# Column-accumulated modulation projection extended to narrower widths and used for more of the modulation groups, with new background rates

A Trainium2 kernel in Tile, reviewed for correctness before it was run.

## The reference

~~~python
import math
import jax, jax.numpy as jnp
from jax import lax
import numpy as np
D_MODEL = 1024
BATCH = 1
SEQ = 128
DEPTH = 2
DEC_BATCH = 1
DEC_SEQ = 256
PAST_LEN = 128
GRID_W = 64
D_FF = 2816
S5_WIDTH = 512
S5_GROUP = 16
S5_GROUPS = S5_WIDTH // S5_GROUP
S5_STATE = 64
CONV_WIDTH = 256
CONV_K = 31
SG_WIDTH = 256
SG_CHUNK = 128
SG_HEADS = 4
SG_HEAD_DIM = SG_WIDTH // SG_HEADS
N_BRANCH = 3
IN_COLS = S5_WIDTH + 2 * CONV_WIDTH + 2 * SG_WIDTH
N_MOD = 9
EPS = 1e-6
kernel_name = 'hybrid_s5_conv_sgmlp_diffusion_step'
def _rmsnorm(x, g):
    xf = x.astype(jnp.float32)
    y = xf * lax.rsqrt(jnp.mean(xf * xf, axis=-1, keepdims=True) + EPS)
    return (y * g.astype(jnp.float32)).astype(x.dtype)
def _layernorm(x, g, b):
    xf = x.astype(jnp.float32)
    mu = jnp.mean(xf, axis=-1, keepdims=True)
    var = jnp.mean(jnp.square(xf - mu), axis=-1, keepdims=True)
    y = (xf - mu) * lax.rsqrt(var + EPS)
    return (y * g.astype(jnp.float32) + b.astype(jnp.float32)).astype(x.dtype)
def _swiglu(h, w1, w2):
    g, u = jnp.split(h @ w1, 2, axis=-1)
    return (jax.nn.silu(g) * u) @ w2
def _cmul(ar, ai, br, bi):
    return ar * br - ai * bi, ar * bi + ai * br
def _ssm_combine(e1, e2):
    a1r, a1i, b1r, b1i = e1
    a2r, a2i, b2r, b2i = e2
    ar, ai = _cmul(a2r, a2i, a1r, a1i)
    br, bi = _cmul(a2r, a2i, b1r, b1i)
    return ar, ai, br + b2r, bi + b2i
def _s5_direction(u, a_re, a_im, log_dt, b_re, b_im, c_re, c_im, h0, reverse):
    f32 = jnp.float32
    a_re = a_re.astype(f32); a_im = a_im.astype(f32)
    b_re = b_re.astype(f32); b_im = b_im.astype(f32)
    c_re = c_re.astype(f32); c_im = c_im.astype(f32)
    dt = jnp.exp(log_dt.astype(f32))[:, None]
    mag = jnp.exp(a_re * dt)
    abar_r, abar_i = mag * jnp.cos(a_im * dt), mag * jnp.sin(a_im * dt)
    den = a_re * a_re + a_im * a_im
    nr, ni = abar_r - 1.0, abar_i
    qr = (nr * a_re + ni * a_im) / den
    qi = (ni * a_re - nr * a_im) / den
    bbar_r = qr[..., None] * b_re - qi[..., None] * b_im
    bbar_i = qr[..., None] * b_im + qi[..., None] * b_re
    bu_r = jnp.einsum('gph,blgh->blgp', bbar_r, u)
    bu_i = jnp.einsum('gph,blgh->blgp', bbar_i, u)
    first = -1 if reverse else 0
    ir, ii = _cmul(abar_r, abar_i, h0[..., 0].astype(f32), h0[..., 1].astype(f32))
    bu_r = bu_r.at[:, first].add(ir)
    bu_i = bu_i.at[:, first].add(ii)
    ar = jnp.broadcast_to(abar_r, bu_r.shape)
    ai = jnp.broadcast_to(abar_i, bu_i.shape)
    _, _, sr, si = lax.associative_scan(_ssm_combine, (ar, ai, bu_r, bu_i), reverse=reverse, axis=1)
    y = jnp.einsum('ghp,blgp->blgh', c_re, sr) - jnp.einsum('ghp,blgp->blgh', c_im, si)
    last = 0 if reverse else -1
    h_final = jnp.stack([sr[:, last], si[:, last]], axis=-1)
    return y, h_final
def _s5_branch(z, P, l, h0):
    bn, L, _ = z.shape
    zf = z.astype(jnp.float32)
    u = zf.reshape(bn, L, S5_GROUPS, S5_GROUP)
    ys, hs = [], []
    for d, rev in ((0, False), (1, True)):
        y, hT = _s5_direction(u, P['s5_a_re'][l, d], P['s5_a_im'][l, d], P['s5_log_dt'][l, d],
                              P['s5_b_re'][l, d], P['s5_b_im'][l, d],
                              P['s5_c_re'][l, d], P['s5_c_im'][l, d], h0[:, d], rev)
        ys.append(y)
        hs.append(hT)
    y = (ys[0] + ys[1]).reshape(bn, L, S5_WIDTH) + P['s5_d'][l].astype(jnp.float32) * zf
    y = jax.nn.gelu(y)
    y = y * jax.nn.sigmoid(y @ P['s5_w_glu'][l].astype(jnp.float32))
    return y.astype(z.dtype), jnp.stack(hs, axis=1)
def _conv_branch(z, P, l):
    a, b = jnp.split(z, 2, axis=-1)
    g = a * jax.nn.sigmoid(b)
    w = P['conv_w'][l].astype(g.dtype)[:, None, :]
    y = lax.conv_general_dilated(g, w, window_strides=(1,), padding=[(CONV_K // 2, CONV_K // 2)],
                                 dimension_numbers=('NWC', 'WIO', 'NWC'),
                                 feature_group_count=CONV_WIDTH)
    y = y + P['conv_b'][l]
    y = _layernorm(y, P['conv_ln_g'][l], P['conv_ln_b'][l])
    return jax.nn.silu(y)
def _sgmlp_branch(z, P, l):
    bn, L, _ = z.shape
    z = jax.nn.gelu(z)
    u, v = jnp.split(z, 2, axis=-1)
    v = _layernorm(v, P['sg_ln_g'][l], P['sg_ln_b'][l])
    v = v.reshape(bn, L // SG_CHUNK, SG_CHUNK, SG_HEADS, SG_HEAD_DIM)
    s = jnp.einsum('hqk,bnkhc->bnqhc', P['sg_w'][l], v) + P['sg_b'][l].T[None, None, :, :, None]
    return u * s.reshape(bn, L, SG_WIDTH)
def _mixer(h, P, l, h0):
    z = h @ P['w_in'][l]
    z_a, z_b, z_c = jnp.split(z, [S5_WIDTH, S5_WIDTH + 2 * CONV_WIDTH], axis=-1)
    y_a, h_final = _s5_branch(z_a, P, l, h0)
    y_b = _conv_branch(z_b, P, l)
    y_c = _sgmlp_branch(z_c, P, l)
    gates = jax.nn.sigmoid(h @ P['w_gate'][l] + P['b_gate'][l])
    g_a, g_b, g_c = jnp.split(gates, N_BRANCH, axis=-1)
    merged = (g_a * (y_a @ P['w_br_a'][l]) + g_b * (y_b @ P['w_br_b'][l])
              + g_c * (y_c @ P['w_br_c'][l]))
    return merged @ P['w_out'][l], h_final
def _layer(x, cond, P, l, h0):
    mod = (jax.nn.silu(cond) @ P['w_mod'][l] + P['b_mod'][l]).reshape(cond.shape[0], N_MOD, 1, D_MODEL)
    sh1, sc1, gt1, sh2, sc2, gt2, sh3, sc3, gt3 = [mod[:, i] for i in range(N_MOD)]
    h = _rmsnorm(x, P['norm_g'][l, 0]) * (1.0 + sc1) + sh1
    x = x + 0.5 * gt1 * _swiglu(h, P['ffn_w1'][l, 0], P['ffn_w2'][l, 0])
    h = _rmsnorm(x, P['norm_g'][l, 1]) * (1.0 + sc2) + sh2
    y, h_final = _mixer(h, P, l, h0)
    x = x + gt2 * y
    h = _rmsnorm(x, P['norm_g'][l, 2]) * (1.0 + sc3) + sh3
    x = x + 0.5 * gt3 * _swiglu(h, P['ffn_w1'][l, 1], P['ffn_w2'][l, 1])
    return x, h_final
def _grid_pos_embed(n_tokens, dim):
    rows = n_tokens // GRID_W
    rr, cc = jnp.meshgrid(jnp.arange(rows, dtype=jnp.float32), jnp.arange(GRID_W, dtype=jnp.float32), indexing='ij')
    quarter = dim // 4
    omega = 1.0 / (10000.0 ** (jnp.arange(quarter, dtype=jnp.float32) / quarter))
    def emb(p):
        ang = p.reshape(-1)[:, None] * omega[None, :]
        return jnp.concatenate([jnp.sin(ang), jnp.cos(ang)], axis=-1)
    return jnp.concatenate([emb(rr), emb(cc)], axis=-1)
def setup_inputs(seed: int = 0) -> dict:
    key = jax.random.key(seed)
    ks = jax.random.split(key, 40)
    f32 = jnp.float32
    def nrm(k, shape, s):
        return jax.random.normal(k, shape, f32) * s
    n_idx = jnp.arange(S5_STATE, dtype=f32)
    s5a = (DEPTH, 2, S5_GROUPS, S5_STATE)
    s5b = (DEPTH, 2, S5_GROUPS, S5_STATE, S5_GROUP)
    s5c = (DEPTH, 2, S5_GROUPS, S5_GROUP, S5_STATE)
    return {
        'x_prompt': nrm(ks[0], (BATCH, SEQ, D_MODEL), 1.0),
        'x_sample': nrm(ks[1], (DEC_BATCH, DEC_SEQ, D_MODEL), 1.0),
        'state_ssm': nrm(ks[2], (DEC_BATCH, DEPTH, 2, S5_GROUPS, S5_STATE, 2), 0.1),
        'c': nrm(ks[3], (DEC_BATCH, D_MODEL), 1.0),
        'c_ctx': nrm(ks[4], (D_MODEL,), 1.0),
        'w_mod': nrm(ks[5], (DEPTH, D_MODEL, N_MOD * D_MODEL), 0.5 * D_MODEL ** -0.5),
        'b_mod': nrm(ks[6], (DEPTH, N_MOD * D_MODEL), 0.02),
        'norm_g': 1.0 + nrm(ks[7], (DEPTH, 3, D_MODEL), 0.02),
        'ffn_w1': nrm(ks[8], (DEPTH, 2, D_MODEL, 2 * D_FF), D_MODEL ** -0.5),
        'ffn_w2': nrm(ks[9], (DEPTH, 2, D_FF, D_MODEL), D_FF ** -0.5),
        'w_in': nrm(ks[10], (DEPTH, D_MODEL, IN_COLS), D_MODEL ** -0.5),
        'w_gate': nrm(ks[11], (DEPTH, D_MODEL, N_BRANCH * D_MODEL), D_MODEL ** -0.5),
        'b_gate': nrm(ks[12], (DEPTH, N_BRANCH * D_MODEL), 0.02),
        's5_a_re': -0.5 + nrm(ks[13], s5a, 0.01),
        's5_a_im': math.pi * n_idx + nrm(ks[14], s5a, 0.01),
        's5_log_dt': jax.random.uniform(ks[15], (DEPTH, 2, S5_GROUPS), f32, math.log(1e-3), math.log(1e-1)),
        's5_b_re': nrm(ks[16], s5b, (2 * S5_GROUP) ** -0.5),
        's5_b_im': nrm(ks[17], s5b, (2 * S5_GROUP) ** -0.5),
        's5_c_re': nrm(ks[18], s5c, S5_STATE ** -0.5),
        's5_c_im': nrm(ks[19], s5c, S5_STATE ** -0.5),
        's5_d': nrm(ks[20], (DEPTH, S5_WIDTH), 1.0),
        's5_w_glu': nrm(ks[21], (DEPTH, S5_WIDTH, S5_WIDTH), S5_WIDTH ** -0.5),
        'w_br_a': nrm(ks[22], (DEPTH, S5_WIDTH, D_MODEL), S5_WIDTH ** -0.5),
        'conv_w': nrm(ks[23], (DEPTH, CONV_K, CONV_WIDTH), CONV_K ** -0.5),
        'conv_b': nrm(ks[24], (DEPTH, CONV_WIDTH), 0.02),
        'conv_ln_g': 1.0 + nrm(ks[25], (DEPTH, CONV_WIDTH), 0.02),
        'conv_ln_b': nrm(ks[26], (DEPTH, CONV_WIDTH), 0.02),
        'w_br_b': nrm(ks[27], (DEPTH, CONV_WIDTH, D_MODEL), CONV_WIDTH ** -0.5),
        'sg_ln_g': 1.0 + nrm(ks[28], (DEPTH, SG_WIDTH), 0.02),
        'sg_ln_b': nrm(ks[29], (DEPTH, SG_WIDTH), 0.02),
        'sg_w': nrm(ks[30], (DEPTH, SG_HEADS, SG_CHUNK, SG_CHUNK), SG_CHUNK ** -0.5),
        'sg_b': 1.0 + nrm(ks[31], (DEPTH, SG_HEADS, SG_CHUNK), 0.02),
        'w_br_c': nrm(ks[32], (DEPTH, SG_WIDTH, D_MODEL), SG_WIDTH ** -0.5),
        'w_out': nrm(ks[33], (DEPTH, D_MODEL, D_MODEL), D_MODEL ** -0.5),
        'final_g': 1.0 + nrm(ks[34], (D_MODEL,), 0.02),
    }
def reference(x_prompt, x_sample, state_ssm, c, c_ctx, w_mod, b_mod, norm_g, ffn_w1, ffn_w2,
              w_in, w_gate, b_gate, s5_a_re, s5_a_im, s5_log_dt, s5_b_re, s5_b_im, s5_c_re, s5_c_im,
              s5_d, s5_w_glu, w_br_a, conv_w, conv_b, conv_ln_g, conv_ln_b, w_br_b,
              sg_ln_g, sg_ln_b, sg_w, sg_b, w_br_c, w_out, final_g):
    P = dict(w_mod=w_mod, b_mod=b_mod, norm_g=norm_g, ffn_w1=ffn_w1, ffn_w2=ffn_w2,
             w_in=w_in, w_gate=w_gate, b_gate=b_gate, s5_a_re=s5_a_re, s5_a_im=s5_a_im,
             s5_log_dt=s5_log_dt, s5_b_re=s5_b_re, s5_b_im=s5_b_im, s5_c_re=s5_c_re, s5_c_im=s5_c_im,
             s5_d=s5_d, s5_w_glu=s5_w_glu, w_br_a=w_br_a, conv_w=conv_w, conv_b=conv_b,
             conv_ln_g=conv_ln_g, conv_ln_b=conv_ln_b, w_br_b=w_br_b, sg_ln_g=sg_ln_g,
             sg_ln_b=sg_ln_b, sg_w=sg_w, sg_b=sg_b, w_br_c=w_br_c, w_out=w_out)
    xc = x_prompt
    h_zero = jnp.zeros((x_prompt.shape[0], 2, S5_GROUPS, S5_STATE, 2), jnp.float32)
    ctx_states = []
    for l in range(DEPTH):
        xc, h_final = _layer(xc, c_ctx[None, :], P, l, h_zero)
        ctx_states.append(h_final)
    y_prompt = _rmsnorm(xc, final_g)
    new_state_ssm = jnp.stack(ctx_states, axis=1)
    xs = x_sample + _grid_pos_embed(x_sample.shape[1], D_MODEL).astype(x_sample.dtype)[None]
    for l in range(DEPTH):
        xs, _ = _layer(xs, c, P, l, state_ssm[:, l])
    y_sample = _rmsnorm(xs, final_g)
    return (y_prompt, y_sample, new_state_ssm)
_first_inputs = setup_inputs
def setup_inputs(seed=0):
    import zlib
    import numpy as np
    out = dict(_first_inputs(seed))
    spreads = {}
    factors = {'state_ssm': 7.45,
     'norm_g': 3.028,
     'b_gate': 8.0,
     's5_a_re': 4.46,
     's5_c_re': 5.996,
     's5_c_im': 6.057,
     'conv_b': 8.0,
     'conv_ln_g': 8.0,
     'conv_ln_b': 8.0,
     'sg_ln_g': 8.0,
     'sg_ln_b': 8.0,
     'sg_b': 8.0,
     'final_g': 2.823}
    for name, (base, spread) in spreads.items():
        noise = np.random.default_rng([zlib.crc32(name.encode()), seed]).standard_normal(out[name].shape)
        drawn = base * np.exp(spread * noise) if base else spread * noise
        out[name] = __import__('jax').numpy.asarray(drawn.astype(out[name].dtype))
    for name, factor in factors.items():
        out[name] = (out[name] * factor).astype(out[name].dtype)
    return out
_narrow_inputs = setup_inputs
def setup_inputs(seed=0):
    out = dict(_narrow_inputs(seed))
    wider = {'s5_a_re': 4.75,
     'conv_ln_g': 9.83,
     'conv_ln_b': 10.3,
     'sg_ln_g': 3.16,
     'sg_ln_b': 3.28,
     'sg_b': 3.29,
     'final_g': 3.14}
    for name, times in wider.items():
        mean = out[name].mean()
        out[name] = (mean + times * (out[name] - mean)).astype(out[name].dtype)
    return out
_drawn_inputs = setup_inputs
def setup_inputs(seed=0):
    import zlib
    import numpy as np
    out = dict(_drawn_inputs(seed))
    spreads = {}
    factors = {}
    for name, (base, spread) in spreads.items():
        noise = np.random.default_rng([zlib.crc32(name.encode()), seed]).standard_normal(out[name].shape)
        drawn = base * np.exp(spread * noise) if base else spread * noise
        out[name] = __import__('jax').numpy.asarray(drawn.astype(out[name].dtype))
    for name, factor in factors.items():
        out[name] = (out[name] * factor).astype(out[name].dtype)
    return out
~~~

## The kernel before

This version passed the check below.

Parts that the change does not touch are left out, as marked.

~~~python
import math
from collections import deque
from functools import partial
from contextlib import ExitStack, nullcontext
import concourse.bass as bass
import concourse.tile as tile
from concourse import mybir
from concourse._compat import with_exitstack
from concourse.masks import make_identity
F32 = mybir.dt.float32
F32R = mybir.dt.float32r
I32 = mybir.dt.int32
AF = mybir.ActivationFunctionType
ALU = mybir.AluOpType
PSUM = bass.MemoryType.PSUM
DRAM = bass.MemoryType.DRAM
P = 128
DEPTH = 2
D = 1024
KD = D // P
NCTX = 128
NLAT = 256
NT = NCTX + NLAT
NX = NT + 2
SEGS = ((0, 0, NCTX), (1, NCTX, NT))
GRID_W = 64
DFF = 2816
FT = DFF // P
CHUNKS = ((0, 8), (8, 16), (16, 22))
NMOD = 9
EPS = 1e-6
G = 32
H = 16
PS = 64
TC = 8
CC = NCTX // TC
CL = NLAT // TC
NCH = CC + CL
EC = CC + 1
EL = CL + 1
NE = EC + EL
CONV_K = 31
PADW = CONV_K // 2
CW = NT + 3 * PADW
CO = CW - 2 * PADW
WU = 1024
MG = 2048
TWO_PI = 2.0 * math.pi
GELU_A = 0.044715
GELU_S = 2.0 * math.sqrt(2.0 / math.pi)
@with_exitstack
def hybrid_step(ctx: ExitStack, tc: tile.TileContext, I, pos_r, pos_c, y_prompt, y_sample, new_state):
# ... lines 53 to 55 left out
    cst = ctx.enter_context(tc.tile_pool(name="cst", bufs=1))
    wrp = ctx.enter_context(tc.tile_pool(name="wrp", bufs=3))
    whp = ctx.enter_context(tc.tile_pool(name="whp", bufs=3))
    hp = ctx.enter_context(tc.tile_pool(name="hp", bufs=1))
    ap_ = ctx.enter_context(tc.tile_pool(name="ap", bufs=9))
    tp = ctx.enter_context(tc.tile_pool(name="tp", bufs=2))
    mx = ctx.enter_context(tc.tile_pool(name="mx", bufs=1))
    sp = ctx.enter_context(tc.tile_pool(name="sp", bufs=1))
    ps_mm = ctx.enter_context(tc.tile_pool(name="ps_mm", bufs=4, space=PSUM))
    ps_ax = ctx.enter_context(tc.tile_pool(name="ps_ax", bufs=2, space=PSUM))
    ps_tb = ctx.enter_context(tc.tile_pool(name="ps_tb", bufs=2, space=PSUM))
    drm = ctx.enter_context(tc.tile_pool(name="drm", bufs=1, space=DRAM))
    def mm_bank():
        return ps_mm.tile([P, 512], F32, tag="mm", name="mm")
    def ax_bank():
        return ps_ax.tile([P, 512], F32, tag="ax", name="ax")
    def tb_bank():
        return ps_tb.tile([P, 512], F32, tag="tb", name="tb")
    def tmp(name, n=NT):
        if n <= 16:
            return tp.tile([P, n], F32, tag="tiny", name=name, bufs=8)
        return tp.tile([P, n], F32, tag="t", name=name, bufs=8)
    def c4(shape, name):
        return sp.tile(shape, F32, tag="c4", name=name, bufs=5)
    def c3(shape, name):
        return sp.tile(shape, F32, tag="c3", name=name, bufs=5)
    def c2(shape, name):
        return sp.tile(shape, F32, tag="c2", name=name, bufs=7)
    def m6(shape, name, dt=F32):
        return mx.tile(shape, dt, tag="m6", name=name, bufs=4)
    def s1(shape, name):
        return sp.tile(shape, F32, tag="s1", name=name, bufs=7)
# ... lines 88 to 105 left out
    ident = cst.tile([P, P], F32, tag="ident", name="ident")
    make_identity(nc, ident)
    ones = cst.tile([P, P], F32, tag="ones", name="ones")
    pool.memset(ones, 1.0)
    eps_t = cst.tile([P, 1], F32, tag="eps", name="eps_t")
    pool.memset(eps_t, EPS)
    def transpose(out, in_, rows):
        pe.transpose(out, in_, ident[:rows, :rows])
    early = {"on": True}
    def ahead():
        return nullcontext() if early["on"] else tc.high_priority()
    def wraw(src, kt, ncol):
        raw = wrp.tile([P, WU], F32, tag="wr", name="wr")
        with ahead():
            nc.sync.dma_start(
                raw[:, : kt * ncol].rearrange("p (k c) -> p k c", c=ncol),
                src.rearrange("(k p) c -> p k c", p=P),
            )
        return raw
    def emit_unit(src, later=None):
        kt, ncol = src.shape[0] // P, src.shape[1]
        raw = wraw(src, kt, ncol)
        n = kt * ncol
        hi = whp.tile([P, WU], F32R, tag="wh", name="wh")
        lo = whp.tile([P, WU], F32R, tag="wl", name="wl")
        if later is None:
            with (ahead() if early["on"] else tc.high_priority(10)):
                split(raw[:, :n], hi[:, :n], lo[:, :n])
        else:
            act.activation(hi[:, :n], raw[:, :n], AF.Copy)
            for a in (slice(0, ncol), slice(ncol, n)):
                later.append(partial(sub, lo[:, a], raw[:, a], hi[:, a].bitcast(F32)))
        return (
            hi[:, :n].rearrange("p (k c) -> p k c", c=ncol),
            lo[:, :n].rearrange("p (k c) -> p k c", c=ncol),
        )
    LOOK = 2
# ... lines 143 to 145 left out
    def prefetch(i):
        while len(ready) <= min(i, len(seq) - 1):
            ready.append(emit_unit(seq[len(ready)]))
    def next_unit(src):
        i = state["i"]
# ... lines 151 to 169 left out
    def flush():
        while small:
            small.popleft()()
    def mcols(m):
        return slice(m * P, (m + 1) * P)
    tracks = []
    def track(gen, rate, start=0):
        tracks.append([gen, rate, -start * rate])
    def tick():
        flush()
        for t in list(tracks):
            t[2] += t[1]
            while t[2] >= 1.0:
                t[2] -= 1.0
                try:
# ... lines 185 to 193 left out
    def kparts(n):
        return [(k, min(k + 4, n)) for k in range(0, n, 4)]
    def proj(srcs, xs, nt=NT, kfirst=False, between=None):
        n = srcs[0].shape[0] // P
        out = [(mm_bank(), mm_bank()) for _ in srcs]
        for k0, k1 in kparts(n):
            for s, o in zip(srcs, out):
# ... lines 201 to 209 left out
                tick()
        return out if len(srcs) > 1 else out[0]
    x = [cst.tile([P, NT], F32, tag=f"x{k}", name=f"x{k}") for k in range(KD)]
    tok = {}
    def load_tokens():
# ... lines 215 to 217 left out
        for t in range(3):
            raw = c4([P, D], "xraw")
            src = I["x_prompt"][0] if t == 0 else I["x_sample"][0, (t - 1) * P : t * P, :]
            nc.sync.dma_start(raw, src)
            raws.append(raw)
        nc.scalar.dma_start(posr, pos_r)
        nc.scalar.dma_start(posc, pos_c)
# ... lines 225 to 241 left out
    def vector_rows(l, q):
        rows = tmp("rows", P)
        rows2 = tmp("rowsb", P)[:76, :]
        q.dma_start(rows2[0:72, :], I["b_mod"][l].rearrange("(k p) -> k p", p=P))
# ... lines 246 to 257 left out
        ):
            src = (I[nm] if nm == "final_g" else I[nm][l]).rearrange(pat, p=P)
            q.dma_start(rows[r0 : r0 + src.shape[0], :], src)
            r0 += src.shape[0]
        return rows, rows2
    def load_vectors(l, rows, rows2):
        b = ax_bank()
        transpose(b[:, :P], rows, P)
        pv = cst.tile([P, P], F32, tag=f"pv{l}", name=f"pv{l}")
        act.activation(pv, b[:, :P], AF.Copy)
# ... lines 268 to 270 left out
        bm = cst.tile([P, 76], F32, tag=f"bm{l}", name=f"bm{l}")
# ... lines 272 to 275 left out
    silu_c = cst.tile([P, KD, 32], F32, tag="silu_c", name="silu_c")
# ... lines 277 to 287 left out
    mod_t = [cst.tile([P, 72, 2], F32, tag=f"mod{l}", name=f"mod{l}") for l in range(DEPTH)]
    sc_t = [[cst.tile([P, KD, 2], F32, tag=f"sc{l}{i}", name=f"sc{l}{i}") for i in range(3)] for l in range(DEPTH)]
    gt_t = [[cst.tile([P, KD, 2], F32, tag=f"gt{l}{i}", name=f"gt{l}{i}") for i in range(3)] for l in range(DEPTH)]
    def mod_group(l, q):
        half = isinstance(q, tuple)
        if half:
            c0 = q[1] * 512
            starts = [c0, c0 + 256, D + c0, D + c0 + 256]
            parts = [I["w_mod"][l][:, :MG].rearrange("r (a b c) -> r a b c", a=2, b=2)[:, :, q[1], :]]
        else:
            n = min(MG, NMOD * D - q * MG)
            starts = [q * MG + i * n // 4 for i in range(4)]
            parts = [I["w_mod"][l][:, q * MG + c : q * MG + c + WU] for c in range(0, n, WU)]
        w = WU * len(parts) // 4
        nb = w // P
        def load(k):
            raws = []
            for src in parts:
                raw = c4([P, WU], "modw") if half and k > 3 else m6([P, WU], "modw")
                dst = raw.rearrange("p (a c) -> p a c", a=2) if half else raw
                with ahead():
                    nc.sync.dma_start(dst, src[k * P : (k + 1) * P])
                raws.append(raw)
            return raws
        if half:
            loaded = [load(k) for k in range(KD)]
            yield
        b = ax_bank()
        for k in range(KD):
            raws = loaded[k] if half else load(k)
            for s in range(4):
                i, c = divmod(s * w, WU)
                pe.matmul(
                    b[32 * s : 32 * s + 32, :w],
                    silu_c[:, k, :],
                    raws[i][:, c : c + w],
                    start=(k == 0),
                    stop=(k == KD - 1),
                    skip_group_check=True,
                )
            yield
        ev = sp.tile([P, 512], F32, tag="c2", name="modev", bufs=7)
        act.activation(ev[:, :w], b[:, :w], AF.Copy)
        yield
        b2 = ax_bank()
        for j in range(nb):
            transpose(b2[:, j * P : (j + 1) * P], ev[:, j * P : (j + 1) * P], P)
        src = b2[:, :w].rearrange("p (b s r) -> p b s r", s=4, r=32)
        for s, c0 in enumerate(starts):
            j0 = c0 // P
            bias = bm_t[l][:, j0 : j0 + nb].unsqueeze(2).to_broadcast([P, nb, 2])
            add(mod_t[l][:, j0 : j0 + nb, :], src[:, :, s, 0:2], bias)
    pick = cst.tile([P, 2, 32], F32, tag="pick", name="pick")
    pool.memset(pick, 0.0)
    for s_ in range(2):
        pool.memset(pick[:, s_, s_ : s_ + 1], 1.0)
    def mod_wide(l, c0, n=WU):
        acc = [c4([P, WU], f"macc{s}") for s in range(2)]
        for k in range(KD):
            raw = m6([P, WU], "modw")
            nc.sync.dma_start(raw, I["w_mod"][l][k * P : (k + 1) * P, c0 : c0 + WU])
            for s in range(2):
                if k == 0:
                    act.activation(acc[s], raw, AF.Copy, scale=silu_c[:, k, s : s + 1])
                else:
                    stt(acc[s], raw, silu_c[:, k, s : s + 1], acc[s])
                yield
        w = WU // 4
        b = ax_bank()
        for s in range(4):
            for i in range(2):
                pe.matmul(
                    b[32 * s : 32 * s + 32, :w],
                    pick[:, i, :],
                    acc[i][:, s * w : (s + 1) * w],
                    start=(i == 0),
                    stop=(i == 1),
                    skip_group_check=True,
                )
        yield
        mod_out(l, b, [c0 + s * w for s in range(4)], w)
        yield
    def mod_out(l, b, starts, w):
        nb = w // P
        ev = sp.tile([P, 512], F32, tag="c2", name="modev", bufs=7)
        act.activation(ev[:, :w], b[:, :w], AF.Copy)
        b2 = ax_bank()
        for j in range(nb):
            transpose(b2[:, j * P : (j + 1) * P], ev[:, j * P : (j + 1) * P], P)
        src = b2[:, :w].rearrange("p (b s r) -> p b s r", s=4, r=32)
        for s, c0 in enumerate(starts):
            j0 = c0 // P
            bias = bm_t[l][:, j0 : j0 + nb].unsqueeze(2).to_broadcast([P, nb, 2])
            add(mod_t[l][:, j0 : j0 + nb, :], src[:, :, s, 0:2], bias)
    def mod_vec(l, i):
        return mod_t[l][:, 8 * i : 8 * i + 8, :]
    def norm_scale(l, i, k0=0, k1=KD):
        g = pv_t[l][:, 8 * i + k0 : 8 * i + k1].unsqueeze(2).to_broadcast([P, k1 - k0, 2])
        stt(sc_t[l][i][:, k0:k1, :], mod_vec(l, 3 * i + 1)[:, k0:k1, :], 1.0, g, op0=ALU.add, op1=ALU.mult)
    def gate_scale(l, i):
        ts_(gt_t[l][i], mod_vec(l, 3 * i + 2), 1.0 if i == 1 else 0.5)
    class Stats:
        def __init__(self):
            self.acc = None
            self.std = tmp("std", 4)
            self.loaded = False
        def on(self, m):
            sq = tmp("sq")
            act.activation(sq, x[m], AF.Square)
            if m == 0:
                self.acc = sq
            else:
                nacc = tmp("sqacc") if m == 1 else self.acc
                add(nacc, self.acc, sq)
                self.acc = nacc
            if m == 4 and not self.loaded:
                self.preload(sq)
        def preload(self, t):
            act.activation(self.std[:, 3:4], t[:, 0:1], AF.Sqrt, bias=eps_t)
            self.loaded = True
        def finish(self, b):
            cs = [slice(t * P, (t + 1) * P) for t in range(3)]
            for t in range(3):
                pe.matmul(b[:, t : t + 1], self.acc[:, cs[t]], ones[:, 0:1], start=True, stop=True)
            act.activation(self.std[:, :3], b[:, :3], AF.Sqrt, bias=eps_t, scale=1.0 / D)
            self.rstd = tmp("rstd", 4)
# ... lines 414 to 423 left out
    class Lead:
# ... lines 425 to 430 left out
        def raw(self):
            k = len(self.xs)
            hi = ap_.tile([P, NX], F32R, tag="ah", name="xh")
            lo = ap_.tile([P, NX], F32R, tag="al", name="xl")
# ... lines 435 to 443 left out
        def steps(self):
# ... lines 445 to 452 left out
            for k in range(KD):
# ... lines 454 to 456 left out
                hi = hp.tile([P, NT], F32R, tag=f"hh{k}", name=f"hh{k}")
                lo = hp.tile([P, NT], F32R, tag=f"hl{k}", name=f"hl{k}")
# ... lines 459 to 468 left out
        def start(self):
            track(self.steps(), 1.0)
        def proj(self, src):
            return proj([src], self.xs, NX, True)
# ... lines 473 to 479 left out
    class First:
# ... lines 481 to 489 left out
        def scale(self, k0):
            for k in range(k0, k0 + 4):
                t = ap_.tile([P, NX], F32, tag="al", name="xr")[:, :NT]
                mul(t, self.rb[:, :NT], x[k])
                self.xr.append(t)
        def half(self, k0, lows=()):
# ... lines 496 to 499 left out
            for k in range(k0, k0 + 4):
                t = self.xr[k]
                hi = hp.tile([P, NT], F32R, tag=f"hh{k}", name=f"hh{k}")
                lo = hp.tile([P, NT], F32R, tag=f"hl{k}", name=f"hl{k}")
# ... lines 504 to 507 left out
                if k > k0:
                    low(k - 1)
                if k - k0 < len(lows):
                    lows[k - k0]()
            low(k0 + 3)
# ... lines 513 to 515 left out
    def a_pair():
        hi = ap_.tile([P, NX], F32R, tag="ah", name="ah")
        lo = ap_.tile([P, NX], F32R, tag="al", name="al")
        return hi[:, :NT], lo[:, :NT]
    def ffn_srcs(l, j):
        w1 = I["ffn_w1"][l, j]
        w2 = I["ffn_w2"][l, j]
        for c0, c1 in CHUNKS:
            for f in range(c0, c1, 2):
                gu = [w1[:, f * P : (f + 2) * P], w1[:, DFF + f * P : DFF + (f + 2) * P]]
                if f == 0 and (l, j) == (0, 0):
                    yield from proj_srcs(gu)
                else:
                    for s in gu:
                        yield from proj_srcs([s])
            for n in range(4):
                yield from proj_srcs([w2[c0 * P : c1 * P, n * 2 * P : (n + 1) * 2 * P]])
    def ffn(l, j, i, ld, nxt, more=None):
        w1 = I["ffn_w1"][l, j]
        w2 = I["ffn_w2"][l, j]
        lead = 0 if more else 4
        if lead:
            ld.start()
        for ci, (c0, c1) in enumerate(CHUNKS):
            acts = []
            for f in range(c0, c1, 2):
                gu = [w1[:, f * P : (f + 2) * P], w1[:, DFF + f * P : DFF + (f + 2) * P]]
                sg = []
# ... lines 544 to 569 left out
                for m in range(2):
                    hl = a_pair()
                    split(av[m], *hl)
                    acts.append(hl)
            last = ci == len(CHUNKS) - 1
            final = isinstance(nxt, Final)
            for n in range(4):
                if final and last and n == 2:
                    track(nxt.steps(), 1.0)
                bs = proj([w2[c0 * P : c1 * P, n * 2 * P : (n + 1) * 2 * P]], acts)
                if last and n == 2 and not final:
                    drain()
                for m in range(2):
                    residual(l, i, 2 * n + m, bs[m])
                    if last:
                        nxt.st.on(2 * n + m)
                        if n >= 2 or final:
                            nxt.raw()
        if not final:
            while len(nxt.xs) < KD:
                nxt.raw()
    ms_d = [drm.tile([P, G, 2, P], F32, tag=f"ms{l}", name=f"ms{l}") for l in range(DEPTH)]
    my_d = [drm.tile([P, G, 2, P], F32, tag=f"my{l}", name=f"my{l}") for l in range(DEPTH)]
    k_d = [drm.tile([G, H, 15, H], F32, tag=f"kd{l}", name=f"kd{l}") for l in range(DEPTH)]
    mi_d = [drm.tile([P, G, P], F32, tag=f"mi{l}", name=f"mi{l}") for l in range(DEPTH)]
    rot_d = [drm.tile([P, 4, 2, G // 4, NE], F32, tag=f"rot{l}", name=f"rot{l}") for l in range(DEPTH)]
    rho_d = [drm.tile([P, 4, G // 4, NE], F32, tag=f"rhod{l}", name=f"rhod{l}") for l in range(DEPTH)]
    px_d = [drm.tile([P, 2, 2, TC, G], F32, tag=f"px{l}", name=f"px{l}") for l in range(DEPTH)]
    NG = DEPTH * G
    rho = cst.tile([P, NG], F32, tag="rho", name="rho")
    q_t = cst.tile([P, 2, NG], F32, tag="q_t", name="q_t")
    e8 = cst.tile([P, 2, NG], F32, tag="e8", name="e8")
    LO, HI = slice(0, PS), slice(PS, P)
# ... lines 603 to 628 left out
    MAGIC = 12582912.0
    def exp_(out, a, w):
        xx, kk, rr, pp = (w[:, i] for i in range(4))
        ts_(xx, a, -87.0, 88.0, op0=ALU.max, op1=ALU.min)
        ts_(kk, xx, 1.0 / LN2)
        ts_(kk, kk, MAGIC, op0=ALU.add)
# ... lines 635 to 649 left out
    def s5_params_in(q):
        raw = c2([NG, 3, 2, PS], "s5raw")
        ldt = tmp("s5ldt", 2)[:NG, :]
        for l in range(DEPTH):
            r = slice(l * G, (l + 1) * G)
            q.dma_start(raw[r, 0], I["s5_a_re"][l].rearrange("d g p -> g d p"))
            q.dma_start(raw[r, 1], I["s5_a_im"][l].rearrange("d g p -> g d p"))
            q.dma_start(ldt[r, :], I["s5_log_dt"][l].rearrange("d g -> g d"))
        return raw, ldt
    def s5_params(raw, ldt):
        q = nc.gpsimd
        pool.tensor_copy(raw[:, 2], ldt.unsqueeze(2).to_broadcast([NG, 2, PS]))
        yield
        yield
        b = tb_bank()
        for i in range(3):
            transpose(b[:, i * NG : (i + 1) * NG], raw[:, i].rearrange("r d p -> r (d p)"), NG)
        a3 = s1([P, 3, NG], "a3")
        act.activation(a3.rearrange("p i n -> p (i n)"), b[:, : 3 * NG], AF.Copy)
        are, aim, dtb = a3[:, 0], a3[:, 1], a3[:, 2]
        small = c4([P, 18, NG], "small")
        u, mag, th, kk, r, y, sn, cs, t, t2, den, nr = (small[:, i] for i in range(12))
        e1, e2, e4 = small[:, 12:14], small[:, 14:16], small[:, 16:18]
        yield from exp_(t, dtb, small[:, 12:16])
        dve.tensor_copy(dtb, t)
        mul(u, are, dtb)
        yield from exp_(mag, u, small[:, 12:16])
        mul(t, mag, mag)
        mul(t, t, t)
# ... lines 679 to 688 left out
        mul(y, r, r)
        def horner(acc, cf):
            ts_(acc, y, cf[0], cf[1], op0=ALU.mult, op1=ALU.add)
            for n, c_ in enumerate(cf[2:]):
                mul(acc, acc, y)
                ts_(acc, acc, c_, op0=ALU.add)
                if n % 3 == 2:
                    yield
        f = math.factorial
        yield
        yield from horner(sn, [(-1.0) ** n / f(2 * n + 1) for n in range(7, -1, -1)])
        yield from horner(cs, [(-1.0) ** n / f(2 * n) for n in range(7, -1, -1)])
        mul(sn, sn, r)
        mul(t, sn, sn)
# ... lines 703 to 705 left out
        yield
        pw = c4([P, 2, TC + 1, NG], "pw")
        dve.memset(pw[:, 0, 0], 1.0)
        dve.memset(pw[:, 1, 0], 0.0)
# ... lines 710 to 726 left out
        done = 1
        while done < TC:
            m = done
            base = [pw[:, i, done].unsqueeze(1).to_broadcast([P, m, NG]) for i in range(2)]
# ... lines 731 to 736 left out
        for w in range(2):
            px = c4([P, DEPTH, 2, TC, G], "px")
            for i in range(2):
                for rows, ix in ((LO, lo_i[w]), (HI, hi_i[w])):
                    src = pw[rows, i, ix, :].rearrange("p n (l g) -> p l n g", l=DEPTH)
                    for l in range(DEPTH):
                        act.activation(px[rows, l, i], src[:, l], AF.Copy)
            for l in range(DEPTH):
                q.dma_start(px_d[l][:, w], px[:, l])
# ... lines 746 to 750 left out
    def s5_rotations(l):
        rot = [c4([P, EL, G], f"rot{i}") for i in range(2)]
        dve.memset(rot[0][:, 0], 1.0)
        dve.memset(rot[1][:, 0], 0.0)
        for i in range(2):
            dve.tensor_copy(rot[i][:, 1], e8[:, i, l * G : (l + 1) * G])
        done = 1
        while done < CL:
            m = done
            base = [rot[i][:, done].unsqueeze(1).to_broadcast([P, m, G]) for i in range(2)]
# ... lines 761 to 764 left out
            if m > 4:
                yield from rest
            else:
                yield
# ... lines 769 to 782 left out
    GB = 8
    GS = 4
    def s5_tables(l):
# ... lines 786 to 804 left out
        yield
        yield from s5_rotations(l)
        kv = k_d[l].rearrange("(b q s) h n c -> b s h q (n c)", q=2, s=4)
        sh = [P, GS, TC, H]
# ... lines 809 to 920 left out
    def gelu_sig(t, src):
        act.activation(t, src, AF.Square, scale=math.sqrt(GELU_A))
        stt(t, t, 1.0, src, op0=ALU.add, op1=ALU.mult)
        act.activation(t, t, AF.Sigmoid, scale=GELU_S)
    def cols(w, c0):
        return w[:, c0 : c0 + 2 * P]
    def jc(v):
        return v.rearrange("p (j c) -> p j c", j=TC)
    LAST = [
# ... lines 930 to 947 left out
    def mixer(l, ld, nxt):
# ... lines 949 to 957 left out
        zd = drm.tile([G, H, TC, NCH], F32, tag=f"z_d{l}", name="z_d")
        yd = drm.tile([NT, G * H], F32, tag=f"y_d{l}", name="y_d")
# ... lines 960 to 975 left out
        U = m6([P, G, NCH], "U")
# ... lines 977 to 984 left out
        def load_to(q):
# ... lines 986 to 991 left out
            for s in range(2):
                t = c4([P, GS, 2, P], "m_ms")
                tq.dma_start(t, ms_d[l][:, q * GB + s * GS : q * GB + (s + 1) * GS])
                d["ms"].append(t)
# ... lines 996 to 1000 left out
        def to_state(q):
            d = st5[q]
            gs = slice(q * GB, (q + 1) * GB)
            XS = c3([P, 2, GB, NE], "m_xs")
# ... lines 1005 to 1060 left out
        def load_from(q):
            d = st5[q]
            d["my"] = []
            for s in range(2):
                t = c4([P, GS, 2, P], "m_my")
                tq.dma_start(t, my_d[l][:, q * GB + s * GS : q * GB + (s + 1) * GS])
                d["my"].append(t)
            d["mi"] = c4([P, GB, P], "m_mi")
            tq.dma_start(d["mi"], mi_d[l][:, q * GB : (q + 1) * GB])
        def from_state(q):
# ... lines 1071 to 1157 left out
        def sg_norm():
# ... lines 1159 to 1169 left out
            dve.reciprocal(rs, rs)
            nb = tmp("vnb", 3)
            stt(nb, mv[:, :, 0], -1.0, rs, op0=ALU.mult, op1=ALU.mult)
            for t in range(3):
                act.activation(
                    v[:, t, :], v[:, t, :], AF.Identity, scale=rs[:, t : t + 1], bias=nb[:, t : t + 1]
                )
        us = []
# ... lines 1178 to 1202 left out
        def sg_out():
            yct = m6([P, 4, NT], "yc", F32R)
            ss = []
            for m in range(2):
# ... lines 1207 to 1220 left out
        def conv_taps(j0, j1):
            for j in range(j0, j1):
                for m, pad in enumerate(pads):
                    w = pv[:, 58 + 2 * j + m : 59 + 2 * j + m]
                    if j == 0:
                        acc = tmp("cacc", CO)
                        ts_(acc, pad[:, 0:CO], w, pv[:, 52 + m : 53 + m], op0=ALU.mult, op1=ALU.add)
                        cv.append(acc)
                    else:
                        stt(cv[m], pad[:, j : j + CO], w, cv[m])
# ... lines 1231 to 1244 left out
        TOK = (0, NCTX + PADW, NCTX + PADW + P)
# ... lines 1246 to 1257 left out
        def conv_scale():
            cst_["cn"] = []
            for m in range(2):
                cn = tmp("cn")
                for a, c0, n in ((0, 0, NCTX), (NCTX, NCTX + PADW, NLAT)):
                    mul(cn[:, a : a + n], cst_["rb"][:, a : a + n], cv[m][:, c0 : c0 + n])
                act.activation(cn, cn, AF.Identity, scale=pv[:, 54 + m : 55 + m], bias=pv[:, 56 + m : 57 + m])
                s = tmp("cs")
                act.activation(s, cn, AF.Sigmoid)
                cst_["cn"].append((cn, s))
        def conv_out():
            ybt = m6([P, 4, NT], "yb", F32R)
            for m, (cn, s) in enumerate(cst_["cn"]):
                mul(cn, cn, s)
# ... lines 1272 to 1274 left out
        def side():
            f = lambda fn, *a: (fn, a)
            tap = [f(conv_taps, j, min(j + 3, CONV_K)) for j in range(0, CONV_K, 3)]
            plan = [
                [f(sg_weights)],
# ... lines 1280 to 1321 left out
        state_in()
        track(side(), 1.0)
        bu = ld.proj(cols(w_in, 1024))
        for m in range(2):
# ... lines 1326 to 1355 left out
        for m in range(2):
            pad = pads[m]
            c0 = 2 * PADW + NCTX
            mul(pad[:, PADW : PADW + NCTX], ba[m][:, :NCTX], sig[m][:, :NCTX])
            mul(pad[:, c0 : c0 + NLAT], ba[m][:, NCTX:NT], sig[m][:, NCTX:])
        def gate(br, n):
            bs = proj([cols(w_gate, br * D + n * 2 * P)], hs)
# ... lines 1363 to 1366 left out
            return out
        acc = [None] * KD
        for n in range(4):
            gts = []
# ... lines 1371 to 1376 left out
            for m in range(2):
                i = 2 * n + m
                acc[i] = ap_.tile([P, NT], F32, tag="ah" if i < 4 else "al", name="acc")
                mul(acc[i], bs[m][:, :NT], gts[m])
        gbs = []
        for n in range(4):
            if n % 2 == 0:
                gbt = m6([P, 4, NT], "gate_b")
            for m, (src, bias) in enumerate(gate(1, n)):
                gt = gbt[:, 2 * (n % 2) + m]
# ... lines 1387 to 1391 left out
        def merge(m, bank, g):
            with tc.high_priority():
                mul(g, bank, g)
            add(acc[m], acc[m], g)
            terms[m] -= 1
            if terms[m] == 0:
                hi = hp.tile([P, NT], F32R, tag=f"hh{m}", name=f"hh{m}")
                lo = hp.tile([P, NT], F32R, tag=f"hl{m}", name=f"hl{m}")
                split(acc[m], hi, lo)
                merged[m] = hi, lo
        gts = []
# ... lines 1403 to 1405 left out
                banks = gate(0, n)
                for bank, bias in banks:
                    gt = tmp("gt")
                    with tc.high_priority():
                        act.activation(gt, bank, AF.Sigmoid, bias=bias)
                    gts.append(gt)
            elif op == "glu":
                bs = proj([cols(I["s5_w_glu"][l], n * 2 * P)], yas)
                for m in range(2):
                    s = tmp("cs")
                    act.activation(s, bs[m][:, :NT], AF.Sigmoid)
                    y = ygs[2 * n + m]
                    mul(y, y, s)
                    hl = a_pair()
                    split(y, *hl)
                    yfs.append(hl)
            else:
                bs = proj([cols(I["w_br_" + op][l], n * 2 * P)], yfs if op == "a" else ybs)
                for m in range(2):
                    i = 2 * n + m
                    merge(i, bs[m][:, :NT], gts[i] if op == "a" else gbs[i])
        drain()
        first = proj([cols(I["w_out"][l], n * 2 * P) for n in range(2)], merged)
        for n in range(4):
            bs = first[n] if n < 2 else proj([cols(I["w_out"][l], n * 2 * P)], merged)
            for m in range(2):
                residual(l, 1, 2 * n + m, bs[m])
                nxt.st.on(2 * n + m)
                nxt.raw()
    def mod_all(l, qs, after):
        for q in qs:
            yield from mod_group(l, q)
            after(l, q)
    def mod_wides(l, qs, after):
        for q in qs:
            for c0 in range(q * MG, min((q + 1) * MG, NMOD * D), WU):
                yield from mod_wide(l, c0)
            after(l, q)
    def after_mod(l, q):
        if isinstance(q, tuple):
            norm_scale(l, 0, 4 * q[1], 4 * q[1] + 4)
        elif q == 0:
            norm_scale(l, 0)
        elif q == 1:
            gate_scale(l, 0)
        elif q == 2:
            norm_scale(l, 1)
            gate_scale(l, 1)
        elif q == 3:
            norm_scale(l, 2)
        else:
            gate_scale(l, 2)
    def tables(l):
        if l == 0:
            yield from s5_params(*s5_params_in(nc.gpsimd))
        yield from s5_tables(l)
    for l in range(DEPTH):
        seq += list(ffn_srcs(l, 0)) + list(mixer_srcs(l)) + list(ffn_srcs(l, 1))
    class Final:
        def __init__(self):
            self.st = Stats()
            self.xo = []
        def raw(self):
            k = len(self.xo)
            t = hp.tile([P, NT], F32, tag=f"hh{k}", name=f"xo{k}")
            ts_(t, x[k], pv_t[0][:, 120 + k : 121 + k])
            self.xo.append(t)
        def turn(self, ks, banks):
            for t, b in enumerate(banks):
                for k in ks:
# ... lines 1476 to 1485 left out
        def out(self):
            self.st.finish(mm_bank())
            self.turn((6, 7), self.hi)
            for t in range(3):
                o = wrp.tile([P, D], F32, tag="wr", name=f"yo{t}")
# ... lines 1491 to 1493 left out
                dst = y_prompt[0] if t == 0 else y_sample[0, (t - 1) * P : t * P, :]
                (nc.sync if t != 1 else nc.scalar).dma_start(dst, o)
    crow = cond_rows()
    load_tokens()
    rows0 = vector_rows(0, nc.gpsimd)
    ld = First()
    mods = mod_all(0, [(0, 0)], after_mod)
    with tc.manual_schedule(engines={mybir.EngineType.Activation, mybir.EngineType.DVE, mybir.EngineType.SP}):
        load_cond(crow)
# ... lines 1503 to 1519 left out
        ready.append(emit_unit(seq[0], lows))
        ld.half(0, lows)
        prefetch(1)
        rest = mod_all(0, [(0, 1)], after_mod)
        next(rest)
        ld.scale(4)
    def second_half():
        yield from rest
        ld.half(4)
        yield
    def settled():
        yield
        early["on"] = False
        yield
    def other_vectors():
        rows1 = vector_rows(1, nc.sync)
        yield
        load_vectors(1, *rows1)
        yield
    second = second_half()
    parts = deque((0, 0, 1, 2, 1, 2, 3, 1))
    def more():
        for _ in range(parts.popleft() if parts else 0):
            next(second)
    track(settled(), 1.0, 2)
    track(other_vectors(), 0.25, 8)
    for l in range(DEPTH):
        if l == 0:
            track(mod_all(0, [1], after_mod), 0.6)
            track(mod_all(0, [2, 3], after_mod), 0.4, 20)
            track(tables(0), 1.9, 8)
        else:
            track(tables(1), 1.6, 8)
            track(mod_all(1, [3, 4], after_mod), 0.5, 10)
        nxt = Lead(l, 1)
        ffn(l, 0, 0, ld, nxt, None if l else more)
        ld, nxt = nxt, Lead(l, 2)
        mixer(l, ld, nxt)
        if l == 0:
            track(mod_all(0, [4], after_mod), 1.0)
            track(mod_all(1, [0], after_mod), 0.4, 14)
            track(mod_wides(1, [1, 2], after_mod), 1.2, 4)
        ld, nxt = nxt, Lead(l + 1, 0) if l + 1 < DEPTH else Final()
        ffn(l, 1, 2, ld, nxt)
        ld = nxt
    ld.out()
_INS = [
    "x_prompt", "x_sample", "state_ssm", "c", "c_ctx", "w_mod", "b_mod", "norm_g", "ffn_w1", "ffn_w2",
    "w_in", "w_gate", "b_gate", "s5_a_re", "s5_a_im", "s5_log_dt", "s5_b_re", "s5_b_im", "s5_c_re", "s5_c_im",
    "s5_d", "s5_w_glu", "w_br_a", "conv_w", "conv_b", "conv_ln_g", "conv_ln_b", "w_br_b",
    "sg_ln_g", "sg_ln_b", "sg_w", "sg_b", "w_br_c", "w_out", "final_g",
]
_OUTS = [
    ((1, NCTX, D), "float32"),
    ((1, NLAT, D), "float32"),
    ((1, DEPTH, 2, G, PS, 2), "float32"),
]
def _positions():
    import numpy as np
    quarter = D // 4
    omega = (1.0 / (np.float32(10000.0) ** (np.arange(quarter, dtype=np.float32) / np.float32(quarter)))).astype(
        np.float32
    )
    def emb(n):
        ang = np.arange(n, dtype=np.float32)[:, None] * omega[None, :]
        e = np.concatenate([np.sin(ang), np.cos(ang)], axis=-1).astype(np.float32)
        return np.ascontiguousarray(e.T.reshape(4, P, n).transpose(1, 0, 2))
    return emb(NLAT // GRID_W), emb(GRID_W)
def kernel(**inputs):
    import numpy as _np
    import concourse.bacc as _bacc
    import concourse.tile as _tile
    from concourse import mybir as _mybir
    from concourse.bass_utils import run_bass_kernel_spmd as _run
    nc = _bacc.Bacc("TRN2", target_bir_lowering=False, num_devices=1)
    arrays, ins, pos, args = {}, {}, [], []
    for name in _INS:
        a = _np.ascontiguousarray(inputs[name])
        arrays[f"in_{name}_dram"] = a
        ins[name] = nc.dram_tensor(
            f"in_{name}_dram", a.shape, _mybir.dt.from_np(a.dtype), kind="ExternalInput"
        ).ap()
    for name, a in zip(("pos_r", "pos_c"), _positions()):
        arrays[f"in_{name}_dram"] = a
        pos.append(nc.dram_tensor(f"in_{name}_dram", a.shape, F32, kind="ExternalInput").ap())
    for i, (shape, dtype) in enumerate(_OUTS):
        dt = _mybir.dt.from_np(_np.dtype(dtype))
        args.append(nc.dram_tensor(f"out_{i}_dram", shape, dt, kind="ExternalOutput").ap())
    with _tile.TileContext(nc) as tc:
        hybrid_step(tc, ins, *pos, *args)
    r = _run(nc, [arrays], core_ids=[0])
    return tuple(r.results[0][f"out_{i}_dram"] for i in range(len(_OUTS)))
~~~

## The change

The modulation vectors can be formed in two ways: by small-M matmuls (`mod_group`), or by accumulating scaled weight rows on ScalarE and VectorE and summing over partitions with a few short matmuls (`mod_wide`). The change lets `mod_wide` take 768 or 512 columns as well as 1024, keeping its accumulators in one `m6` tile when the width is below `WU`. Group 4 of layer 0 and groups 3 and 4 of layer 1 move to this path, taking fp32 matmuls off TensorE. Start ticks and rates are retuned so that each vector is ready before its consumer.

~~~diff
--- before.py
+++ after.py
@@ -341,22 +341,27 @@
     pool.memset(pick, 0.0)
     for s_ in range(2):
         pool.memset(pick[:, s_, s_ : s_ + 1], 1.0)
     def mod_wide(l, c0, n=WU):
-        acc = [c4([P, WU], f"macc{s}") for s in range(2)]
+        if n == WU:
+            acc = [c4([P, WU], f"macc{s}") for s in range(2)]
+        else:
+            both = m6([P, 2, n], "maccs")
+            acc = [both[:, s] for s in range(2)]
         for k in range(KD):
-            raw = m6([P, WU], "modw")
-            nc.sync.dma_start(raw, I["w_mod"][l][k * P : (k + 1) * P, c0 : c0 + WU])
+            raw = m6([P, n], "modw")
+            nc.sync.dma_start(raw, I["w_mod"][l][k * P : (k + 1) * P, c0 : c0 + n])
             for s in range(2):
                 if k == 0:
                     act.activation(acc[s], raw, AF.Copy, scale=silu_c[:, k, s : s + 1])
                 else:
                     stt(acc[s], raw, silu_c[:, k, s : s + 1], acc[s])
                 yield
-        w = WU // 4
+        w = 2 * P
+        bands = n // w
         b = ax_bank()
-        for s in range(4):
-            for i in range(2):
+        for i in range(2):
+            for s in range(bands):
                 pe.matmul(
                     b[32 * s : 32 * s + 32, :w],
                     pick[:, i, :],
                     acc[i][:, s * w : (s + 1) * w],
@@ -364,18 +369,19 @@
                     stop=(i == 1),
                     skip_group_check=True,
                 )
         yield
-        mod_out(l, b, [c0 + s * w for s in range(4)], w)
+        mod_out(l, b, [c0 + s * w for s in range(bands)], w)
         yield
     def mod_out(l, b, starts, w):
         nb = w // P
+        rows = 32 * len(starts)
         ev = sp.tile([P, 512], F32, tag="c2", name="modev", bufs=7)
-        act.activation(ev[:, :w], b[:, :w], AF.Copy)
+        act.activation(ev[:rows, :w], b[:rows, :w], AF.Copy)
         b2 = ax_bank()
         for j in range(nb):
-            transpose(b2[:, j * P : (j + 1) * P], ev[:, j * P : (j + 1) * P], P)
-        src = b2[:, :w].rearrange("p (b s r) -> p b s r", s=4, r=32)
+            transpose(b2[:, j * rows : (j + 1) * rows], ev[:rows, j * P : (j + 1) * P], rows)
+        src = b2[:, : nb * rows].rearrange("p (b s r) -> p b s r", b=nb, r=32)
         for s, c0 in enumerate(starts):
             j0 = c0 // P
             bias = bm_t[l][:, j0 : j0 + nb].unsqueeze(2).to_broadcast([P, nb, 2])
             add(mod_t[l][:, j0 : j0 + nb, :], src[:, :, s, 0:2], bias)
@@ -1435,12 +1441,15 @@
     def mod_all(l, qs, after):
         for q in qs:
             yield from mod_group(l, q)
             after(l, q)
-    def mod_wides(l, qs, after):
+    def mod_wides(l, qs, after, n=WU):
         for q in qs:
-            for c0 in range(q * MG, min((q + 1) * MG, NMOD * D), WU):
-                yield from mod_wide(l, c0)
+            c0, end = q * MG, min((q + 1) * MG, NMOD * D)
+            while c0 < end:
+                m = min(n, end - c0)
+                yield from mod_wide(l, c0, m)
+                c0 += m
             after(l, q)
     def after_mod(l, q):
         if isinstance(q, tuple):
             norm_scale(l, 0, 4 * q[1], 4 * q[1] + 4)
@@ -1549,17 +1558,19 @@
             track(mod_all(0, [2, 3], after_mod), 0.4, 20)
             track(tables(0), 1.9, 8)
         else:
             track(tables(1), 1.6, 8)
-            track(mod_all(1, [3, 4], after_mod), 0.5, 10)
+            track(mod_wides(1, [3], after_mod, 768), 1.1, 6)
         nxt = Lead(l, 1)
         ffn(l, 0, 0, ld, nxt, None if l else more)
         ld, nxt = nxt, Lead(l, 2)
         mixer(l, ld, nxt)
         if l == 0:
-            track(mod_all(0, [4], after_mod), 1.0)
+            track(mod_wides(0, [4], after_mod), 2.0)
             track(mod_all(1, [0], after_mod), 0.4, 14)
-            track(mod_wides(1, [1, 2], after_mod), 1.2, 4)
+            track(mod_wides(1, [1, 2], after_mod), 1.6, 12)
+        else:
+            track(mod_wides(1, [4], after_mod), 1.6)
         ld, nxt = nxt, Lead(l + 1, 0) if l + 1 < DEPTH else Final()
         ffn(l, 1, 2, ld, nxt)
         ld = nxt
     ld.out()
~~~

## The check

The check is the build for the chip, then a run in the instruction-level simulator with its race detector on. The run must end, and the outputs must be finite and agree with the reference within bounds. The ways it can end:

A. it passes
B. a data race: two accesses to the same memory (SBUF, PSUM or DRAM) that nothing orders, a PSUM bank conflict among them
C. a semaphore race: a wait that different increments can meet, or an increment or clear that is not ordered with a wait and can change what the wait sees
D. deadlock or hang: instructions wait on each other for ever, whether the build finds the cycle, the simulator stops, or the run times out
E. NaN or inf turns up in an output or on the way
F. wrong values: finite, but they differ from the reference by more than the check allows
G. a read of memory that was never written or still holds another tile's data, or an access out of bounds
H. the build refuses the kernel: no space, an operand or instruction that the hardware rules do not allow, or a check of the builder such as low-precision accumulation
I. the chip stops the program with an error

## The review, before the run

**Column coverage.** For `mod_wides(1, [3], after_mod, 768)`, `c0` runs 6144, 6912, 7680 with widths 768, 768, 512. Bands of 256 give 3, 3 and 2 starts, which cover 6144..8191 exactly. These are vectors 6 and 7, which `norm_scale(1, 2)` and the third norm need. Group 4 is one width-1024 call covering 8192..9215, so `mod_t[:, 64:72]` is complete before `gate_scale(l, 2)`.

**Partial-row PSUM reads.** With three bands only rows 0..95 of `b` are written. `mod_out` copies `b[:rows, :w]` with `rows = 32 * len(starts)`, so the unwritten quadrant is never read. `ev` is likewise written and read only on `[:rows]`. Each transpose takes `[96,128]` or `[64,128]` with `ident[:rows, :rows]`; the old code already transposes 64 and 76 rows. The output column is `j*rows + 32*s + r`, which matches `rearrange("p (b s r) -> p b s r", b=nb, r=32)`. At width 1024, `rows` is 128 and the old layout returns.

**Accumulation groups.** The loop now has `i` outside `s`, so up to four groups are open in one bank. Each group owns a different 32-partition quadrant. The Trainium skill's PSUM page states that a starting matmul clears bits only in the bank and the quadrants it writes. `mod_group` already interleaves `start=(k == 0)` over the same four quadrants. The second pass therefore adds to the first.

**Space.** `both` is `[P, 2, 768]`, or 1536 floats. `U` is 32·48 = 1536 and `yc` is 4·384 = 1536, so the `m6` slot does not grow. PSUM pools are unchanged.

**Slots, `m6` (4).** In layer 1's first FFN, `both` is held for a whole trip and each raw for two steps, leaving three slots to rotate raws. Raws are released by the two accumulations that follow them. In layer 0's second FFN the accumulators are in `c4`; one wide raw and a pair from `mod_all(1, [0])` need three.

**Slots, `c4` (5).** `mod_wides(0, [4])` has 18 yields plus a final step. At rate 2.0 it ends at tick 10, before `mod_wides(1, [1, 2])` starts after tick 12. Only two accumulators are live at once. Layer 1's group 3 avoids `c4` while `tables(1)` uses it, and group 4 runs after those tables are drained.

**Slots, `ax` (2).** A wide trip holds `b` only from its matmuls to the `ev` copy, then takes `b2`. `mod_group` also releases `b` by its `ev` copy before asking for `b2`. Neither holds one bank while waiting for a second, so neither closes a cycle by itself.

**Read before write of the gates.** This is the largest risk, since the gates are now produced just in time.
- A K=8 projection ticks twice, so the first chunk's eight projections give 16 ticks. The first down projection gives two more before `residual`.
- Layer 0's group 4 ends at tick 10.
- Layer 1's group 4 takes 19 steps at 1.6 and ends at tick 12. No `drain()` protects the final FFN, but 12 is below 18.
- Layer 1's group 3 takes 55 steps at 1.1 from tick 6 and ends near tick 56.
- Layer 1's groups 1 and 2 take 73 steps at 1.6 from tick 12 and end near tick 58.
- An FFN's `drain()` falls after about 66 ticks, so groups 1, 2 and 3 are complete.

**Ordering and numerics.** All accesses are to Tile tiles, so RAW and WAR are tracked, including the `both[:, s]` views. Both halves are written at `k == 0` before any `stt` reads them. Arithmetic stays fp32, and `pick` selects one condition per output row. `raw` and `acc` have equal width `n`.

**Least trusted place.** The sharing of `m6` in layer 1's first FFN deserves the least trust, because most of `s5_tables` is not shown. If it held several `m6` tiles, the long-lived `both` could starve the raws. The visible parts of the S5 setup use the `sp` pool, and the previous version took two `m6` tiles per step there.

Chances: A 92%, B 1%, C 0.5%, D 2.5%, E 0.5%, F 1%, G 1.5%, H 1%, I 0%.

Forecast: A.

## The result

The version passed the check. It also gave the right result on a Trainium2 chip.

## An earlier try

An earlier version of this change read memory that it had not written, or went out of bounds:

~~~text
RuntimeError: Attempt to read data for sbuf tensor gt12_123 (id: 31) accessed memory that's uninitialized
~~~

From that version to this one:

~~~diff
--- before.py
+++ after.py
@@ -1563,19 +1563,19 @@
         nxt = Lead(l, 1)
         ffn(l, 0, 0, ld, nxt, None if l else more)
         ld, nxt = nxt, Lead(l, 2)
         mixer(l, ld, nxt)
         if l == 0:
             track(mod_wides(0, [4], after_mod), 2.0)
             track(mod_all(1, [0], after_mod), 0.4, 14)
             track(mod_wides(1, [1, 2], after_mod), 1.6, 12)
         else:
-            track(mod_wides(1, [4], after_mod), 0.8, 4)
+            track(mod_wides(1, [4], after_mod), 1.6)
         ld, nxt = nxt, Lead(l + 1, 0) if l + 1 < DEPTH else Final()
         ffn(l, 1, 2, ld, nxt)
         ld = nxt
     ld.out()
 _INS = [
     "x_prompt", "x_sample", "state_ssm", "c", "c_ctx", "w_mod", "b_mod", "norm_g", "ffn_w1", "ffn_w2",
     "w_in", "w_gate", "b_gate", "s5_a_re", "s5_a_im", "s5_log_dt", "s5_b_re", "s5_b_im", "s5_c_re", "s5_c_im",
     "s5_d", "s5_w_glu", "w_br_a", "conv_w", "conv_b", "conv_ln_g", "conv_ln_b", "w_br_b",
     "sg_ln_g", "sg_ln_b", "sg_w", "sg_b", "w_br_c", "w_out", "final_g",
~~~

## Which parts matter

Each of these was run through the same check:

- the change without its part at lines 345 to 348 (from `acc = [c4([P, WU], f"macc{s}") for s in range(2)]`) of the kernel before: passed the check
- the change without its part at lines 368 to 368 (from `mod_out(l, b, [c0 + s * w for s in range(4)], w)`) of the kernel before: read memory that it had not written, or went out of bounds ("RuntimeError: Attempt to read data for psum tensor ax_10775 (id: 330) accessed memory that's potentially conflicting with /   - ax_9278 (line 71, id: 293) /   - ax_9744 (line 71, id: 307)")

## Why

**The final gate is written before its first read, by a count of ticks.** `gt_t[1][2]`, tag `gt12`, is written by `gate_scale(1, 2)`, which `after_mod` calls once group 4 of layer 1 is finished. Before the change, that group was tracked in layer 1's first FFN. Now it is tracked just ahead of the FFN that consumes it.

Tile orders a read after a write only if the write comes earlier in the traced code. Here that depends on how often `tick()` advances the generator. `mod_wide` yields 16 times in its k loop and twice more, so `after` runs on the 19th step.

- In the passing version, `track(mod_wides(1, [4], after_mod), 1.6)` reaches 19 steps at tick 12, since 19 / 1.6 = 11.9.
- In the earlier try, rate 0.8 with start 4 begins at −3.2, so 0.8·T − 3.2 ≥ 19 first holds at tick 28.
- The consumer is `residual(l, i, 2 * n + m, bs[m])`. The first chunk has four f steps of two projections, and each projection ticks twice through `kparts(8)`, which makes 16 ticks. The first down projection adds two. The read is traced at about tick 18.

Twelve is before 18 and 28 is after it. The earlier try stopped on exactly this tensor: "Attempt to read data for sbuf tensor gt12_123 (id: 31) accessed memory that's uninitialized". The shown difference to the passing version is that one `track` line, so this run decides the point.

`drain()` could not have helped. It is skipped when `final` is true, and it stands in the last chunk, whereas `residual` runs in every chunk.

The other gate moved to the wide path, layer 0's group 4 at rate 2.0, finishes at tick 10. Its deadline is the same 18.

**Narrow widths read only the PSUM rows that were written.** Width 768 fills three bands of 32 rows and width 512 fills two. `mod_out` sizes its copy by `rows = 32 * len(starts)`, so the list must have `bands` entries.

With line 368 left as `range(4)`, `rows` becomes 128 and the `ev` copy takes in at least one quadrant that no matmul of that trip wrote. That run failed with "Attempt to read data for psum tensor ax_10775 (id: 330) accessed memory that's potentially conflicting with", naming two earlier `ax` tiles. The slot still held other tiles' bytes there.

**Four groups in one bank.** With `for i in range(2)` outermost, every band is opened before any is closed. The bands start at partitions `32 * s`, so each is its own quadrant. The Trainium skill's PSUM page says that a starting matmul clears written-bits only in the quadrants it writes. Two bands opened this way at different columns of one quadrant of that bank would lose the first band's partial sum; this was not run.

**The accumulators' pool is not what makes it correct.** Without lines 345 to 348 of the change, the accumulators stay in `c4` at width `WU`, and each trip loads 1024 columns. That run passed. The extra columns are scaled and accumulated but never reach the matmul, because its loop stops at `bands`, and the furthest load of these three trips ends at column 7680 + 1024 = 8704, below 9216. The sharing of `c4` with `tables(1)` did not deadlock either. The narrow `m6` tile was therefore not needed to pass.

**Not settled.** The body of `residual` is omitted, and those of `tick`, `proj` and `ffn` are partly omitted, so the consumer's tick of 18 is a count from the visible loops. By this count the runs put the failure at a finish near 28 and the pass at 12; rates in between were not run.

## On a chip

The version gave the right result on a Trainium2 chip, so nothing is left open for this run. For the variant with `range(4)`, for which no chip run is shown, the PSUM page gives reason for care: PSUM data persists from earlier use, so a stale quadrant can be read as ordinary numbers, whereas the simulator refused the read.

## The review in hindsight

The forecast was right. The deciding step was "Layer 1's group 4 takes 19 steps at 1.6 and ends at tick 12. No `drain()` protects the final FFN, but 12 is below 18." The earlier try confirms that place: by the same count its rate finishes at tick 28, and it failed on `gt12`. The step "`mod_out` copies `b[:rows, :w]` with `rows = 32 * len(starts)`, so the unwritten quadrant is never read" is borne out by the run without line 368, where `rows` no longer followed the bands.

One real flaw is the closing choice of place. The review called the gates "the largest risk" and then named "The sharing of `m6` in layer 1's first FFN" as least trusted. The margin of six ticks on the gate was the fragile number. The line "Layer 1's group 3 avoids `c4` while `tables(1)` uses it" is true, but the run with `c4` accumulators shows that passing did not depend on it.

## What to carry to other kernels

When background work is interleaved by rates and start ticks, treat each rate as a deadline: count the generator's steps to its last write and the consumer's ticks to its first read. A framework that orders accesses by traced order cannot repair a write that is traced after the read. When a fixed number of PSUM bands becomes variable, check that every later copy, transpose and output list uses the same number, because one leftover constant can read a quadrant that nothing wrote in that trip.
